# A change to a kernel

A Trainium2 kernel in Tile. Each change is traced through the code before it is run; then its result is given, and at the end why.

## The inputs

From the reference program:

~~~python
D_MODEL = 1024
BATCH = 1
SEQ = 256
DEPTH = 2
DEC_BATCH = 8
DEC_SEQ = 4
PAST_LEN = 2048
PAGE_SIZE = 128
N_MIXERS = 2
N_GDN_LAYERS = (DEPTH + 1) // 2
N_SSM_LAYERS = DEPTH // 2
CONV_WIDTH = 4
EPS = 1e-6
GDN_QK_HEADS = 8
GDN_V_HEADS = 16
GDN_HEAD_DIM = 128
GDN_QK_DIM = GDN_QK_HEADS * GDN_HEAD_DIM
GDN_V_DIM = GDN_V_HEADS * GDN_HEAD_DIM
GDN_CONV_DIM = 2 * GDN_QK_DIM + GDN_V_DIM
GDN_PROJ = GDN_CONV_DIM + GDN_V_DIM + 2 * GDN_V_HEADS
GDN_CHUNK = 64
SSM_D_INNER = 2 * D_MODEL
SSM_HEAD_DIM = 64
SSM_HEADS = SSM_D_INNER // SSM_HEAD_DIM
SSM_GROUPS = 4
SSM_STATE = 128
SSM_CONV_DIM = SSM_D_INNER + 2 * SSM_GROUPS * SSM_STATE
SSM_PROJ = SSM_D_INNER + SSM_CONV_DIM + SSM_HEADS
SSM_CHUNK = 64
FFN_HIDDEN = ((-(-8 * D_MODEL // 3) + 255) // 256) * 256
kernel_name = "hybrid_gdn_ssd_adaln_decode_step"
~~~

The reference program's inputs, by name, type and shape:

~~~text
x_prompt: float32 [1, 256, 1024]
x_sample: float32 [8, 4, 1024]
c_prompt: float32 [1, 1024]
c_sample: float32 [8, 1024]
state_gdn: float32 [1, 8, 16, 128, 128]
state_gdn_conv: float32 [1, 8, 3, 4096]
state_ssm: float32 [1, 8, 32, 64, 128]
state_ssm_conv: float32 [1, 8, 3, 3072]
w_mod: float32 [2, 1024, 6144]
b_mod: float32 [2, 6144]
norm_mix: float32 [2, 1024]
norm_ffn: float32 [2, 1024]
norm_final: float32 [1024]
gdn_w_in: float32 [1, 1024, 6176]
gdn_conv_w: float32 [1, 4, 4096]
gdn_a_log: float32 [1, 16]
gdn_dt_bias: float32 [1, 16]
gdn_norm: float32 [1, 128]
gdn_w_out: float32 [1, 2048, 1024]
ssm_w_in: float32 [1, 1024, 5152]
ssm_conv_w: float32 [1, 4, 3072]
ssm_conv_b: float32 [1, 3072]
ssm_a_log: float32 [1, 32]
ssm_dt_bias: float32 [1, 32]
ssm_d: float32 [1, 32]
ssm_norm: float32 [1, 2048]
ssm_w_out: float32 [1, 2048, 1024]
ffn_w_gate_up: float32 [2, 1024, 5632]
ffn_w_down: float32 [2, 2816, 1024]
~~~

## The kernel

This version passes the check below. Parts that the changes do not touch are left out, as marked.

~~~python
from contextlib import ExitStack
import concourse.bass as bass
import concourse.tile as tile
from concourse import mybir
from concourse._compat import with_exitstack
F32 = mybir.dt.float32
F32R = mybir.dt.float32r
I32 = mybir.dt.int32
AF = mybir.ActivationFunctionType
ALU = mybir.AluOpType
ADD, SUB, MUL, MIN, MAX = ALU.add, ALU.subtract, ALU.mult, ALU.min, ALU.max
P = 128
NP_ = 256
NS = 32
NT = NP_ + NS
NB = 8
DM = 1024
KD = DM // P
# ... lines 19 to 22 left out
def tile_hybrid_step(ctx: ExitStack, tc: tile.TileContext, I, O, dbg=None, stop=None):
    nc = tc.nc
    V, S, G, T, SY = nc.vector, nc.scalar, nc.gpsimd, nc.tensor, nc.sync
# ... lines 26 to 28 left out
    const = ctx.enter_context(tc.tile_pool(name="const", bufs=1))
# ... lines 30 to 32 left out
    pss = ctx.enter_context(tc.tile_pool(name="pss", bufs=1, space=bass.MemoryType.PSUM))
    dram = ctx.enter_context(tc.tile_pool(name="dram", bufs=1, space=bass.MemoryType.DRAM))
    def pm(shape, name, tag="f"):
        t = psm.tile([P, 512], F32, tag=tag, name=name)
        n = 1
        for s in shape[1:]:
            n *= s
        v = t[:shape[0], :n]
        if len(shape) == 3:
            v = v.rearrange("p (a b) -> p a b", a=shape[1])
        elif len(shape) == 4:
            v = v.rearrange("p (a b c) -> p a b c", a=shape[1], b=shape[2])
        return v
    def mm(out, lhsT, rhs, start=True, stop=True):
        T.matmul(out, lhsT=lhsT, rhs=rhs, start=start, stop=stop)
    def stt(out, a, s, b, o0, o1):
        V.scalar_tensor_tensor(out=out, in0=a, scalar=s, in1=b, op0=o0, op1=o1)
    def tt(out, a, b, op):
        V.tensor_tensor(out=out, in0=a, in1=b, op=op)
    def ts(out, a, s1, s2, o0, o1=ALU.bypass):
        V.tensor_scalar(out=out, in0=a, scalar1=s1, scalar2=s2, op0=o0, op1=o1)
    def act(out, a, f, bias=0.0, scale=1.0, accum=None):
        if accum is None:
            S.activation(out=out, in_=a, func=f, bias=bias, scale=scale)
        else:
            S.activation(out=out, in_=a, func=f, bias=bias, scale=scale, accum_out=accum)
    def cp(out, a):
        S.activation(out=out, in_=a, func=AF.Copy)
    ident = const.tile([P, P], F32, name="ident")
    ones = const.tile([P, P], F32, name="ones")
    triU = const.tile([P, P], F32, name="triU")
    mKQ = const.tile([P, 2, P], F32, name="mKQ")
    mS = const.tile([P, 2, P], F32, name="mS")
    lstS = const.tile([P, P], F32, name="lstS")
    strict32 = const.tile([P, 32], F32, name="strict32")
    eps = const.tile([P, 1], F32, name="eps")
    def sel(ap, pattern, base, cm, op=ALU.is_ge, fill=0.0):
        G.affine_select(out=ap, in_=ap, pattern=pattern, compare_op=op, fill=fill, base=base,
                        channel_multiplier=cm)
# ... lines 72 to 87 left out
    lastS = const.tile([P, P], F32, name="lastS")
# ... lines 89 to 94 left out
    hh = const.tile([P, KD, NT], F32R, name="hh")
    hl = const.tile([P, KD, NT], F32R, name="hl")
    vT = [const.tile([P, P], F32, name=f"vT{i}") for i in range(4)]
    csT = const.tile([P, KD, 32], F32, name="csT")
    with tc.tile_pool(name="boot", bufs=1) as bp:
# ... lines 100 to 107 left out
        xt = []
# ... lines 109 to 129 left out
        for i, (t, n) in enumerate(xt):
            for g in range(2):
                px = pm([P, 4, P], "px")
# ... lines 133 to 143 left out
    nwssm = vT[3][:, 0:16]
# ... lines 145 to 147 left out
    def raw_tile(name):
        return wp.tile([P, 1024], F32, tag="raw", name=name, bufs=4)
    def sqt(name):
        return wp.tile([P, NT], F32, tag="sq", name=name, bufs=3)
    def mod_steps(l, s, m):
# ... lines 153 to 163 left out
        pt = pm([P, 2, P], "pt")
# ... lines 165 to 178 left out
    def fill(n=1):
        while n > 0 and todo:
            try:
                next(todo[0])
                n -= 1
            except StopIteration:
                todo.pop(0)
# ... lines 186 to 188 left out
    class Norm:
        def add(self, k):
            if k == 0:
                self.ss = pm([P, NT], "ss", "m")
            sq = sqt("sq")
# ... lines 194 to 216 left out
    def residual(k, ps, gt):
        stt(x[:, k, 0:NP_], ps[:, 0:NP_], gt[:, k, 0:1], x[:, k, 0:NP_], MUL, ADD)
        u = wp.tile([P, NS], F32, tag="ru", name="ru", bufs=2)
        tt(u.rearrange("p (b t) -> p b t", t=4), ps[:, NP_:NT].rearrange("p (b t) -> p b t", t=4),
           gt[:, k, 1:9].unsqueeze(2).to_broadcast([P, NB, 4]), MUL)
        tt(x[:, k, NP_:NT], x[:, k, NP_:NT], u, ADD)
    def dense_chunk(ps, W, c0, k0, nk, nK, xh, xl):
        r = raw_tile("rw")
        n = nk * 256
        SY.dma_start(r[:, :n].rearrange("p (k c) -> p k c", c=256),
                     W[k0 * P:(k0 + nk) * P, c0:c0 + 256].rearrange("(k p) c -> p k c", p=P))
# ... lines 228 to 230 left out
        tt(wl[:, :n], r[:, :n], wh[:, :n].bitcast(F32), SUB)
        for m in range(2):
            for k in range(nk):
                o = k * 256 + m * P
                kk = k0 + k
                mm(ps[m], wh[:, o:o + P], xh[:, kk, :], start=(kk == 0), stop=False)
                mm(ps[m], wl[:, o:o + P], xh[:, kk, :], start=False, stop=False)
                mm(ps[m], wh[:, o:o + P], xl[:, kk, :], start=False, stop=(kk == nK - 1))
            yield
    def dense_g(ps, W, c0, nK, xh, xl):
        ps.extend(psd.tile([P, NT], F32, tag="d", name="pd") for _ in range(2))
        for k0 in range(0, nK, 4):
            yield from dense_chunk(ps, W, c0, k0, min(4, nK - k0), nK, xh, xl)
    def dense(W, c0, nK, xh, xl):
        ps = []
        for _ in dense_g(ps, W, c0, nK, xh, xl):
            pass
        return ps
    def weave(*work):
        work = [(g, n) for g, n in work if g is not None]
        top = max(n for _, n in work)
        done = [0] * len(work)
        for i in range(1, top + 1):
            for w, (g, n) in enumerate(work):
                while done[w] * top < i * n:
                    done[w] += 1
                    next(g, None)
# ... lines 258 to 263 stand in the diff
    def dense32(W, c0, xh, xl):
        ps = psd.tile([P, NT], F32, tag="d", name="pd")
        r = raw_tile("rw32")
        rv = r[:, :KD * 32].rearrange("p (k c) -> p k c", c=32)
        SY.dma_start(rv, W[:, c0:c0 + 32].rearrange("(k p) c -> p k c", p=P))
        wh = wp.tile([P, 1024], F32R, tag="wh", name="wh32", bufs=2)
        wl = wp.tile([P, 1024], F32R, tag="wl", name="wl32", bufs=2)
        G.memset(wh.bitcast(F32), 0.0)
        G.memset(wl.bitcast(F32), 0.0)
        whv = wh.rearrange("p (k c) -> p k c", c=P)
        wlv = wl.rearrange("p (k c) -> p k c", c=P)
        cp(whv[:, :, 0:32], rv)
        tt(wlv[:, :, 0:32], rv, whv[:, :, 0:32].bitcast(F32), SUB)
        for k in range(KD):
            mm(ps, whv[:, k, :], xh[:, k, :], start=(k == 0), stop=False)
            mm(ps, wlv[:, k, :], xh[:, k, :], start=False, stop=False)
            mm(ps, whv[:, k, :], xl[:, k, :], start=False, stop=(k == KD - 1))
        return ps
    def newton_rsqrt(sp, out, a, n, nm):
        y = sp.tile([P, n], F32, tag=nm + "y", name="ny")
        u = sp.tile([P, n], F32, tag=nm + "u", name="nu")
        ts(y.bitcast(I32), a.bitcast(I32), -0.5, 1597463007.0, MUL, ADD)
        for it in range(3):
            tt(u, y, y, MUL)
            stt(u, u, -0.5, a, MUL, MUL)
            stt(out if it == 2 else y, u, 1.5, y, ADD, MUL)
    def softplus(sp, y, n, nm):
        m = sp.tile([P, n], F32, tag=nm + "m", name="spm")
        e = sp.tile([P, n], F32, tag=nm + "e", name="spe")
        q = sp.tile([P, n], F32, tag=nm + "q", name="spq")
        p = sp.tile([P, n], F32, tag=nm + "p", name="spp")
        ts(m, y, 0.0, None, MAX)
        stt(e, y, -1.0, y, MUL, MIN)
        act(e, e, AF.Exp)
        ts(q, e, 2.0, None, ADD)
        V.reciprocal(out=q, in_=q)
        tt(e, e, q, MUL)
        tt(q, e, e, MUL)
        ts(p, q, 1.0 / 17.0, None, MUL)
        for k in range(7, 0, -1):
            stt(p, p, 1.0 / (2 * k + 1), q, ADD, MUL)
        stt(p, p, 1.0, e, ADD, MUL)
        stt(y, p, 2.0, m, MUL, ADD)
# ... lines 307 to 310 left out
    class Conv:
# ... lines 312 to 315 left out
        def group(self, g):
            sp = self.sp
            ht = sp.tile([24, 512], F32, tag="ht", name="ht", bufs=1)
# ... lines 319 to 325 left out
        def block(self, ps, c):
            sp, cw = self.sp, self.cw
# ... lines 328 to 355 left out
        def silu(a, out_p, out_s, split=False):
            src = a[:, 0:256]
            act(out_p, src.rearrange("p (c t) -> p c t", c=2) if split else src, AF.Silu)
            act(out_s.rearrange("p (b t) -> p b t", t=4), smp(a), AF.Silu)
# ... lines 360 to 366 left out
        for h2 in range(2):
# ... lines 368 to 376 left out
    def gdn(gt1, nrm):
        W = I["gdn_w_in"][0]
        gst = ExitStack()
        gp = gst.enter_context(tc.tile_pool(name="gp", bufs=1))
        sp = gst.enter_context(tc.tile_pool(name="gsp", bufs=2))
        pj = gst.enter_context(tc.tile_pool(name="gpj", bufs=16))
        pjt = lambda dt, n: pj.tile([P, 576], dt, tag="pj", name=n)
        dtb = gp.tile([P, 16], F32, name="dtb")
        nea = gp.tile([P, 16], F32, name="nea")
# ... lines 386 to 389 left out
        p0s = ExitStack()
        p0 = p0s.enter_context(tc.tile_pool(name="gp0", bufs=1))
# ... lines 392 to 415 left out
        pcu = pm([16, 256], "pcu")
        for c in range(2):
            mm(pcu[:, c * P:(c + 1) * P], g[:, c, :], triU)
        cumT = p0.tile([16, 256], F32, name="cumT")
        cp(cumT, pcu)
        pca = pm([4, P], "pca")
        mm(pca, gA, mS[:, 1, :])
        cumST = p0.tile([4, P], F32, name="cumST")
        cp(cumST, pca)
        cumd = dram.tile([16, 256], F32, name="cumd")
        cumq = dram.tile([4, 32, 32], F32, name="cumq")
        cumsd = dram.tile([4, P], F32, name="cumsd")
# ... lines 428 to 432 left out
        pcx = pm([P, 3, 16], "pcx")
# ... lines 434 to 437 left out
        cum = gp.tile([P, 2, 16], F32, name="cum")
# ... lines 439 to 441 left out
        cumA = gp.tile([P, 4], F32, name="cumA")
# ... lines 443 to 450 left out
        cbs = gp.tile([P, 4, P], F32, name="cbs")
        SY.dma_start(cbs, cumsd[:].partition_broadcast(P))
        plast = pm([P, 2, 16], "plast")
# ... lines 454 to 465 left out
        ss = gp.tile([P, 2, 18], F32, name="ssq")
# ... lines 467 to 479 left out
        cv = Conv(sp, cwg, I["state_gdn_conv"][0], 32, O[3][0, 0], O[7][0], False)
# ... lines 481 to 483 left out
        def z_pair(j):
            r, q = j // 4, j % 4
            ps = []
            yield from dense_g(ps, W, 4096 + j * 256, KD, hh, hl)
            zs = sp.tile([P, 2, 256], F32, tag="zs", name="zs", bufs=4)
            for e in range(2):
                act(zs[:, e, :], ps[e][:, 0:NP_], AF.Silu)
                act(zsm[:, r, e, q, :], ps[e][:, NP_:NT], AF.Silu)
            zss[j] = zs
            yield
# ... lines 494 to 523 left out
        def s0_products(r, kms):
            for xx in range(2):
                G.tensor_copy(kms[xx].rearrange("p (b y) -> p b y", y=132)[:, :, 0:128].rearrange(
                    "p b (q t) -> p b q t", q=4)[:, :, :, 0:4],
                    kqs[:, r, xx].rearrange("p q (b t) -> p b q t", t=4))
            pa = pss.tile([P, 2, 256], F32, tag="s", name="spa")
            for b in range(NB):
                s0 = raw_tile("s0")
                SY.dma_start(s0.rearrange("p (h v) -> p h v", h=8),
                             I["state_gdn"][0, b, 8 * r:8 * r + 8].rearrange("h k v -> k h v"))
                for xx in range(2):
                    for q in range(4):
                        mm(pa[32 * q:32 * q + 32, xx, :],
                           kms[xx][:, b * P + 32 * q:b * P + 32 * q + 32], s0[:, 256 * q:256 * q + 256],
                           start=(b == 0 and xx == 0), stop=(b == NB - 1 and xx == 1))
                yield
            cp(KSQ[:, r].rearrange("p x e v -> p x (e v)"), pa)
        with tc.tile_pool(name="gp1", bufs=1) as p1:
            Kt = p1.tile([P, 2, 8, P], F32, name="Kt")
            ksr = p1.tile([P, 8, NS], F32, name="ksr")
            D = p1.tile([P, 32, 32], F32, name="D")
# ... lines 545 to 602 left out
            for jj in range(31):
                n, w = 31 - jj, jj + 1
                tm = p1.tile([P, 256], F32, tag="ftm", name="ftm")
                tv = tm[:, 0:n * w].rearrange("p (i c) -> p i c", c=w)
# ... lines 607 to 611 left out
            kms = [p1.tile([P, 1056], F32, name=f"kms{xx}") for xx in range(2)]
# ... lines 613 to 627 left out
        p2 = gst.enter_context(tc.tile_pool(name="gp2", bufs=2))
        ogt = {}
        def c1(n):
            return p2.tile([P, 2, P], F32, tag="c1", name=n, bufs=3)
        def fac(n):
            return p2.tile([P, 2, 2, P], F32, tag=n, name=n)
# ... lines 634 to 639 left out
        def pre(j):
# ... lines 641 to 644 left out
            cb = p2.tile([P, 2, 2, P], F32, tag="cb", name="cb", bufs=1)
# ... lines 646 to 652 left out
            for c in range(2):
# ... lines 654 to 662 left out
                pt = pm([P, P], "pkt2")
# ... lines 664 to 686 left out
        def scan(j):
            vt, zs = vts.pop(j), zss.pop(j)
            PP, U, Kd = pres.pop(j)
            hs_ = lambda a, c, e: a[:, c, 2 * j + e:2 * j + e + 1]
# ... lines 691 to 753 left out
        def sample(r):
# ... lines 755 to 759 left out
            cb = cbs[:, 2 * r:2 * r + 2, :]
# ... lines 761 to 785 left out
            t2 = c1("ss")
# ... lines 787 to 789 left out
            tt(epA[:, r], t2, p, SUB)
            po = apply_n([cb[:, e, :] for e in range(2)], epA[:, r])
            yield
            tt(qo, po, qo, ADD)
            oss = p2.tile([P, 2], F32, tag="soss", name="soss")
            for e in range(2):
                act(junk, qo[:, e, :], AF.Square, accum=oss[:, e:e + 1])
            ts(oss, oss, rq2[:, 16 + r:17 + r], 1.0 / P, MUL, MUL)
            ts(oss, oss, EPS, None, ADD)
            rr = p2.tile([P, 2], F32, tag="srr", name="srr")
            newton_rsqrt(p2, rr, oss, 2, "n2")
            ts(rr, rr, rq[:, 16 + r:17 + r], None, MUL)
            pO = pm([P, 2, P], "spO")
            for e in range(2):
                ts(qo[:, e, :], qo[:, e, :], rr[:, e:e + 1], None, MUL)
                T.transpose(pO[:, e, :], qo[:, e, :], ident)
            yield
            zv = zsm[:, r].rearrange("p e q t -> p (e q t)")
            stt(zv, pO.rearrange("p e t -> p (e t)"), nwg, zv, MUL, MUL)
            yield
        def sample_out(r, qs):
            for q in qs:
                oh, ol = ogt[4 * r + q]
                og = zsm[:, r, :, q, :]
                cp(oh[:, :, NP_:NT], og)
                tt(ol[:, :, NP_:NT], og, oh[:, :, NP_:NT].bitcast(F32), SUB)
# ... lines 816 to 835 stand in the diff
                 (seq(v_pair(4), z_pair(4), mods(4)), 16),
# ... lines 837 to 845 stand in the diff
        if dbg is not None and "ogh" in dbg:
            for j in range(8):
                SY.dma_start(dbg["ogh"][:, 2 * j:2 * j + 2], ogt[j][0].bitcast(F32))
                SY.dma_start(dbg["ogl"][:, 2 * j:2 * j + 2], ogt[j][1].bitcast(F32))
        flush()
        run(proj)
        gst.close()
    def ffn(l, gt2, nrm, late):
        fst = ExitStack()
        fp = fst.enter_context(tc.tile_pool(name=f"ffn{l}", bufs=1))
        ah = fp.tile([P, KF, NT], F32R, name="ah")
        al = fp.tile([P, KF, NT], F32R, name="al")
        W, WD = I["ffn_w_gate_up"][l], I["ffn_w_down"][l]
        work = late(fst)
        for p_ in range(KF // 2):
            pg = dense(W, p_ * 256, KD, hh, hl)
            gs = []
            for m in range(2):
                t = fp.tile([P, NT], F32, tag="gs", name="gs", bufs=4)
                act(t, pg[m], AF.Silu)
                gs.append(t)
            pu = dense(W, FFN + p_ * 256, KD, hh, hl)
            for m in range(2):
                k = 2 * p_ + m
# ... lines 870 to 872 left out
                tt(al[:, k, :], t, ah[:, k, :].bitcast(F32), SUB)
            fill(2)
            for _ in range(2):
                next(work, None)
        flush()
        for _ in work:
            pass
        for _ in out_proj(WD, KF, ah, al, gt2, nrm):
            pass
        fst.close()
# ... lines 883 to 890 left out
    def late_gdn(fst):
        lp = fst.enter_context(tc.tile_pool(name="lateg", bufs=1))
# ... lines 893 to 897 left out
        for h2 in range(2):
# ... lines 899 to 901 left out
            pattern(lp, pk.rearrange("p a b -> p (a b)"), [KB[v][:, 512 * h2:512 * h2 + 512] for v in range(2)],
                    [(cK[:, v:v + 1], mK[:, v:v + 1]) for v in range(2)], 512, "lk")
        ddA = lp.tile([P, 4, P], F32, name="ddA")
        for i in range(4):
            ts(ddA[:, i, :], epA[:, i // 2, i % 2, :], bteA[:, i:i + 1], None, MUL)
        DB = lp.tile([P, 2, 4, 256], F32R, name="DB")
        for q in range(4):
            pd = pm([P, 512], "ld")
            mm(pd, selB[:, q, :], ddA.rearrange("p a b -> p (a b)"))
# ... lines 911 to 913 left out
        for b in range(NB):
            bq, v = b // 2, b % 2
            s = slice(32 * bq, 32 * bq + 32)
            for r in range(2):
                s0 = lp.tile([P, 1024], F32, tag="st", name="s0u", bufs=4)
                s0v = s0.rearrange("p (h v) -> p h v", h=8)
                SY.dma_start(s0v, I["state_gdn"][0, b, 8 * r:8 * r + 8].rearrange("h k v -> k h v"))
                for q2 in range(2):
                    pu = pm([P, 4, P], "lu")
                    for i in range(2):
                        q = 2 * q2 + i
                        mm(pu[:, 2 * i:2 * i + 2, :].rearrange("p e v -> p (e v)"),
                           KB[v][s, (4 * r + q) * P:(4 * r + q + 1) * P], DB[s, r, q, :])
                    for i in range(4):
                        h = 4 * q2 + i
                        stt(s0v[:, h, :], s0v[:, h, :], elS[:, 2 * r + h % 2, h // 2, b:b + 1], pu[:, i, :], MUL, ADD)
                SY.dma_start(O[6][0, b, 8 * r:8 * r + 8].rearrange("h k v -> k h v"), s0v)
                yield
    def ssm(gt1, nrm):
        W = I["ssm_w_in"][0]
        gst = ExitStack()
        gp = gst.enter_context(tc.tile_pool(name="sp0", bufs=1))
        yh = gp.tile([P, 16, NT], F32R, name="yh")
        yl = gp.tile([P, 16, NT], F32R, name="yl")
        dtb = gp.tile([P, 32], F32, name="sdtb")
# ... lines 939 to 1184 stand in the diff
            pass
        gst.close()
    def late_ssm(fst):
        lp = fst.enter_context(tc.tile_pool(name="lates", bufs=1))
        bB = lp.tile([P, 4, P], F32, name="bB")
        G.tensor_copy(bB.rearrange("p j (b s t) -> p (j b) s t", s=4, t=4),
                      BCs[:, 0].rearrange("p q (b t) -> p (q b) t", t=4).unsqueeze(2).to_broadcast([P, 32, 4, 4]))
        pk = pm([P, 4, P], "lb")
        for i in range(4):
            T.transpose(pk[:, i, :], bB[:, i, :], ident)
        BB = lp.tile([P, 4, 2, P], F32R, name="BB")
        pattern(lp, pk.rearrange("p a b -> p (a b)"), [BB[:, :, v, :] for v in range(2)],
                [(cK[:, v:v + 1], mK[:, v:v + 1]) for v in range(2)], 512, "lb",
                lambda a: a.rearrange("p (g n) -> p g n", g=4))
        XB = lp.tile([P, 4, 512], F32R, name="XB")
        for g in range(4):
            xB = lp.tile([P, 4, P], F32, tag="xB", name="xB", bufs=2)
            for s_ in range(4):
                G.tensor_copy(xB.rearrange("p k (b s t) -> p k b s t", s=4, t=4)[:, :, :, s_, :],
                              xsA[:, :, g, :].rearrange("p k (b t) -> p k b t", t=4))
            px = pm([P, 8, 64], "lx")
            for k in range(4):
                T.transpose(px[:, 2 * k:2 * k + 2, :].rearrange("p a b -> p (a b)"), xB[:, k, :], ident)
            xw = lp.tile([P, 8, 64], F32, tag="xw", name="xw", bufs=2)
            tt(xw, px, dtwB[:, 8 * g:8 * g + 8].unsqueeze(2).to_broadcast([P, 8, 64]), MUL)
            pattern(lp, xw.rearrange("p a b -> p (a b)"), [XB[:, g, :]], [(cD, pat[:, 1:2])], 512, "lx")
        yield
        for bq in range(4):
            s = slice(32 * bq, 32 * bq + 32)
            for h2 in range(2):
                hv = []
                for v in range(2):
                    t = lp.tile([P, 1024], F32, tag="st", name="h0u", bufs=4).rearrange("p (k n) -> p k n", k=8)
                    SY.dma_start(t, I["state_ssm"][0, 2 * bq + v, 16 * h2:16 * h2 + 16].rearrange(
                        "(k e) p n -> (e p) k n", e=2))
                    hv.append(t)
                for k2 in range(4):
                    pu = pm([P, 2, 2, P], "lsu")
                    for i in range(2):
                        k = 2 * k2 + i
                        g, pp = 2 * h2 + k // 4, k % 4
                        mm(pu[:, i].rearrange("p v n -> p (v n)"), XB[s, g, pp * P:(pp + 1) * P],
                           BB[s, g].rearrange("p v n -> p (v n)"))
                    for i in range(2):
                        k = 2 * k2 + i
                        g, pp = 2 * h2 + k // 4, k % 4
# ... lines 1231 to 1250 left out
    c2 = ctx.enter_context(tc.tile_pool(name="const2", bufs=1))
# ... lines 1252 to 1260 left out
    with tc.tile_pool(name="boot2", bufs=1) as bp:
# ... lines 1262 to 1278 left out
    xsA = c2.tile([P, 4, 4, NS], F32, name="xsA")
    dtwB = c2.tile([P, 32], F32, name="dtwB")
    elP = c2.tile([P, 4, 32], F32, name="elP")
    BCs = c2.tile([P, 2, 4, NS], F32, name="BCs")
# ... lines 1283 to 1304 left out
    with tc.tile_pool(name="fin", bufs=1) as fp:
# ... lines 1306 to 1309 left out
        for i, n in enumerate((P, P, NS)):
            yt = fp.tile([P, DM], F32, name="yt", tag="yt", bufs=3)
            for g in range(2):
                p_ = pm([P, 4, P], "py")
# ... lines 1314 to 1327 left out
def kernel(**inputs):
# ... lines 1329 to 1334 left out
    arrays, I, O = {}, {}, []
    for name in _INS:
        a = _np.ascontiguousarray(inputs[name])
        arrays[f"in_{name}_dram"] = a
        I[name] = nc.dram_tensor(f"in_{name}_dram", a.shape, _mybir.dt.from_np(a.dtype), kind="ExternalInput").ap()
    for i, shape in enumerate(_OUTS):
        O.append(nc.dram_tensor(f"out_{i}_dram", shape, _mybir.dt.float32, kind="ExternalOutput").ap())
# ... lines 1342 to 1345 left out
~~~

## The check

Each version is built for the chip and then run in the instruction-level simulator with its race detector on. The run must end, and the outputs must be finite and agree with the reference within bounds. A version can fail by a data race, a semaphore race, a deadlock, NaN or inf, wrong values, a read of memory that it has not written, or a refusal by the build. The simulator fills memory that was never written with NaN and refuses most reads of bytes that still belong to an earlier tile. Tile gives a tile its slot at its first write; tiles of one tag take their slots in the order in which the code first writes them, while other ready work may be reordered; a deadlock over slots is found when the kernel is built.

## Change 1, to the kernel above

~~~diff
--- before.py
+++ after.py
@@ -258,6 +258,14 @@
         for g, _ in work:
             for _ in g:
                 pass
+    def take(g, n):
+        for _ in range(n):
+            next(g, None)
+            yield
+    def mods(n):
+        for _ in range(n):
+            fill(1)
+            yield
     def chain_gens(*gens):
         for g in gens:
             yield from g
@@ -816,20 +824,12 @@
             yield
         def seq(*g):
             return chain_gens(*g)
-        def mods(n):
-            for _ in range(n):
-                fill(1)
-                yield
         class OV:
             def __init__(self, i):
                 self.i = i
             def __getitem__(self, k):
                 return ogt[k[1] // 2][self.i][:, k[1] % 2, :]
         proj = out_proj(I["gdn_w_out"][0], 16, OV(0), OV(1), gt1, nrm)
-        def some(g, n):
-            for _ in range(n):
-                next(g)
-                yield
         run = lambda g: [None for _ in g]
         run(pre(0))
         fills = [(seq(v_pair(2), mods(8), v_pair(3)), 22),
@@ -837,9 +837,9 @@
                  (seq(v_pair(5), z_pair(5), mods(4)), 16),
                  (seq(v_pair(6), mods(2), z_pair(6)), 14),
                  (seq(sample(0), v_pair(7), mods(2), sample_out(0, range(4))), 21),
-                 (seq(z_pair(7), some(proj, 8), mods(4)), 17),
+                 (seq(z_pair(7), take(proj, 8), mods(4)), 17),
                  (seq(sample(1), mods(4), sample_out(1, range(2))), 14),
-                 (seq(some(proj, 4), mods(8), sample_out(1, range(2, 3))), 13)]
+                 (seq(take(proj, 4), mods(8), sample_out(1, range(2, 3))), 13)]
         for j in range(8):
             weave((scan(j), 14), (pre(j + 1) if j < 7 else None, 13), fills[j])
         run(sample_out(1, range(3, 4)))
@@ -939,246 +939,291 @@
         nea = gp.tile([P, 32], F32, name="snea")
         SY.dma_start(dtb, I["ssm_dt_bias"][0].partition_broadcast(P))
         SY.dma_start(nea, I["ssm_a_log"][0].partition_broadcast(P))
-        act(nea, nea, AF.Exp)
-        ts(nea, nea, -1.0, None, MUL)
         Dp = gp.tile([P, 16], F32, name="Dp")
         for e in range(2):
             SY.dma_start(Dp[64 * e:64 * e + 64],
                          I["ssm_d"][0].rearrange("(k e) -> e k", e=2)[e].partition_broadcast(64))
-        p0s = ExitStack()
-        p0 = p0s.enter_context(tc.tile_pool(name="ssp0", bufs=1))
-        pdt = dense32(W, 5120, hh, hl)
-        dtT = p0.tile([32, 512], F32, name="dtT")
-        cp(dtT[:, 0:NP_], pdt[0:32, 0:NP_])
-        cp(dtT[:, 256:384].rearrange("p (q t) -> p q t", q=4),
-           pdt[0:32, NP_:NT].unsqueeze(1).to_broadcast([32, 4, NS]))
-        cp(dtT[:, 384:512].rearrange("p (b s t) -> p b s t", s=4, t=4),
-           pdt[0:32, NP_:NT].rearrange("p (b t) -> p b t", t=4).unsqueeze(2).to_broadcast([32, NB, 4, 4]))
-        ptd = pm([P, 4, 32], "ptd")
-        for i in range(4):
-            T.transpose(ptd[:, i, :], dtT[:, i * P:(i + 1) * P], ident[:32, :32])
+        BC = gp.tile([P, 8, NP_], F32, name="BC")
+        Bt = gp.tile([P, 2, 4, P], F32, name="Bt")
+        zsA = gp.tile([P, 4, 4, NS], F32, name="zsA")
         dt = gp.tile([P, 4, 32], F32, name="dt")
-        tt(dt, ptd, dtb.unsqueeze(1).to_broadcast([P, 4, 32]), ADD)
-        softplus(p0, dt.rearrange("p a b -> p (a b)"), 128, "ss")
         la = gp.tile([P, 4, 32], F32, name="la")
-        tt(la, dt, nea.unsqueeze(1).to_broadcast([P, 4, 32]), MUL)
         laA = gp.tile([P, 8], F32, name="laA")
         dtA = gp.tile([P, 8], F32, name="dtA")
-        for q in range(4):
-            s = slice(32 * q, 32 * q + 32)
-            V.tensor_copy(laA[s], la[s, 2, 8 * q:8 * q + 8])
-            V.tensor_copy(dtA[s], dt[s, 2, 8 * q:8 * q + 8])
-        pcu = pm([32, 256], "spcu")
-        for c in range(2):
-            mm(pcu[:, c * P:(c + 1) * P], la[:, c, :], triU)
-        cumT = p0.tile([32, 256], F32, name="scumT")
-        cp(cumT, pcu)
-        pca = pm([8, P], "spca")
-        mm(pca, laA, mS[:, 1, :])
-        cumST = p0.tile([8, P], F32, name="scumST")
-        cp(cumST, pca)
-        els = p0.tile([8, 32], F32, name="els")
-        act(els, cumST[:, 3:P:4], AF.Exp)
+        cum = gp.tile([P, 2, 32], F32, name="scum")
+        cumA = gp.tile([P, 8], F32, name="scumA")
+        te = gp.tile([P, 2, 32], F32, name="te")
+        c01 = gp.tile([P, 32], F32, name="c01")
+        EyS = gp.tile([P, 4, P], F32, name="EyS")
+        yoff = gp.tile([P, 4, 4, NS], F32, name="yoff")
+        cbs = gp.tile([P, 8, P], F32, name="scbs")
+        sp = gst.enter_context(tc.tile_pool(name="sp1", bufs=2))
         cumd = dram.tile([32, 256], F32, name="scumd")
         cumsd = dram.tile([8, P], F32, name="scumsd")
         eld = dram.tile([8, 32], F32, name="eld")
-        SY.dma_start(cumd, cumT)
-        SY.dma_start(cumsd, cumST)
-        SY.dma_start(eld, els)
-        for e in range(2):
-            SY.dma_start(elP[64 * e:64 * e + 64],
-                         eld.rearrange("(k e) x -> e k x", e=2)[e].partition_broadcast(64))
-        pcx = pm([P, 4, 32], "spcx")
-        for c in range(2):
-            T.transpose(pcx[:, c, :], cumT[:, c * P:(c + 1) * P], ident[:32, :32])
-        T.transpose(pcx[:, 2, 0:8], cumST, ident[:8, :8])
-        mm(pcx[:, 3, :], lstS, la[:, 3, :])
-        cum = gp.tile([P, 2, 32], F32, name="scum")
-        V.tensor_copy(cum, pcx[:, 0:2, :])
-        cumA = gp.tile([P, 8], F32, name="scumA")
-        V.tensor_copy(cumA, pcx[:, 2, 0:8])
-        act(dtwB, pcx[:, 3, :], AF.Exp)
-        tt(dtwB, dtwB, dt[:, 3, :], MUL)
-        ecA = gp.tile([P, 8], F32, name="ecA")
-        act(ecA, cumA, AF.Exp)
-        plast = pm([P, 2, 32], "splast")
-        mm(plast.rearrange("p c h -> p (c h)"), lastS, cum.rearrange("p c h -> p (c h)"))
-        te = gp.tile([P, 2, 32], F32, name="te")
-        tt(te, plast, cum, SUB)
-        nb01 = gp.tile([P, 32], F32, name="nb01")
-        V.tensor_copy(nb01, te[:, 0, :])
-        tt(te[:, 0, :], te[:, 0, :], plast[:, 1, :], ADD)
-        act(te, te, AF.Exp)
-        p0s.close()
-        sps = ExitStack()
-        sp = sps.enter_context(tc.tile_pool(name="sp1", bufs=2))
+        f2 = lambda a: a.rearrange("p a b -> p (a b)")
+        f3 = lambda a: a.rearrange("p a b c -> p (a b c)")
+        def half_tile(name):
+            return sp.tile([P, 4 * 384], F32, tag="sD", name=name)
+        def decays():
+            act(nea, nea, AF.Exp)
+            ts(nea, nea, -1.0, None, MUL)
+            pdt = dense32(W, 5120, hh, hl)
+            base, at_ = half_tile("dt0"), [0]
+            class Carve:
+                @staticmethod
+                def tile(shape, dtype=F32, tag=None, name=None):
+                    o = at_[0]
+                    at_[0] += shape[1]
+                    return base[0:shape[0], o:o + shape[1]]
+            dtT = Carve.tile([32, 512])
+            cp(dtT[:, 0:NP_], pdt[0:32, 0:NP_])
+            cp(dtT[:, 256:384].rearrange("p (q t) -> p q t", q=4),
+               pdt[0:32, NP_:NT].unsqueeze(1).to_broadcast([32, 4, NS]))
+            cp(dtT[:, 384:512].rearrange("p (b s t) -> p b s t", s=4, t=4),
+               pdt[0:32, NP_:NT].rearrange("p (b t) -> p b t", t=4).unsqueeze(2).to_broadcast([32, NB, 4, 4]))
+            yield
+            ptd = pm([P, 4, 32], "ptd", "m")
+            for i in range(4):
+                T.transpose(ptd[:, i, :], dtT[:, i * P:(i + 1) * P], ident[:32, :32])
+            tt(dt, ptd, dtb.unsqueeze(1).to_broadcast([P, 4, 32]), ADD)
+            softplus(Carve, f2(dt), 128, "ss")
+            tt(la, dt, nea.unsqueeze(1).to_broadcast([P, 4, 32]), MUL)
+            for q in range(4):
+                s = slice(32 * q, 32 * q + 32)
+                V.tensor_copy(laA[s], la[s, 2, 8 * q:8 * q + 8])
+                V.tensor_copy(dtA[s], dt[s, 2, 8 * q:8 * q + 8])
+            yield
+            pcu = pm([32, 256], "spcu", "m")
+            for c in range(2):
+                mm(pcu[:, c * P:(c + 1) * P], la[:, c, :], triU)
+            cumT = Carve.tile([32, 256])
+            cp(cumT, pcu)
+            SY.dma_start(cumd, cumT)
+            pca = pm([8, P], "spca", "m")
+            mm(pca, laA, mS[:, 1, :])
+            cumST = Carve.tile([8, P])
+            cp(cumST, pca)
+            SY.dma_start(cumsd, cumST)
+            els = Carve.tile([8, 32])
+            act(els, cumST[:, 3:P:4], AF.Exp)
+            SY.dma_start(eld, els)
+            yield
+            for e in range(2):
+                SY.dma_start(elP[64 * e:64 * e + 64],
+                             eld.rearrange("(k e) x -> e k x", e=2)[e].partition_broadcast(64))
+                SY.dma_start(EyS[64 * e:64 * e + 64],
+                             cumsd.rearrange("(k e) x -> e k x", e=2)[e].partition_broadcast(64))
+            SY.dma_start(cbs, cumsd[:].partition_broadcast(P))
+            pcx = pm([P, 4, 32], "spcx", "m")
+            for c in range(2):
+                T.transpose(pcx[:, c, :], cumT[:, c * P:(c + 1) * P], ident[:32, :32])
+            T.transpose(pcx[:, 2, 0:8], cumST, ident[:8, :8])
+            mm(pcx[:, 3, :], lstS, la[:, 3, :])
+            V.tensor_copy(cum, pcx[:, 0:2, :])
+            V.tensor_copy(cumA, pcx[:, 2, 0:8])
+            act(dtwB, pcx[:, 3, :], AF.Exp)
+            tt(dtwB, dtwB, dt[:, 3, :], MUL)
+            yield
+            plast = pm([P, 2, 32], "splast", "m")
+            mm(f2(plast), lastS, f2(cum))
+            tt(te, plast, cum, SUB)
+            ts(c01, te[:, 0, :], -1.0, None, MUL)
+            tt(te[:, 0, :], te[:, 0, :], plast[:, 1, :], ADD)
+            act(te, te, AF.Exp)
+            yield
+            for i in range(8):
+                ts(cbs[:, i, :], cbs[:, i, :], cumA[:, i:i + 1], 0.0, SUB, MIN)
+            act(cbs, cbs, AF.Exp)
+            act(EyS, EyS, AF.Exp)
+            yield
         cv = Conv(sp, cws, I["state_ssm_conv"][0], 24, O[5][0, 0], O[9][0], True)
-        BC = gp.tile([P, 8, NP_], F32, name="BC")
-        Bt = gp.tile([P, 2, 4, P], F32, name="Bt")
-        for p_ in range(4):
-            ps = dense(W, 4096 + p_ * 256, KD, hh, hl)
+        def bc_pair(p_):
+            ps = []
+            yield from dense_g(ps, W, 4096 + p_ * 256, KD, hh, hl)
             for m in range(2):
                 k = 2 * p_ + m
                 at = cv.block(ps[m], 16 + k)
                 Conv.silu(at, BC[:, k, :], BCs[:, k // 4, k % 4, :])
+                yield
             if p_ < 2:
                 pb = pm([P, 2, 2, P], "pbt")
                 for m in range(2):
                     for c in range(2):
                         T.transpose(pb[:, c, m, :], BC[:, 2 * p_ + m, c * P:(c + 1) * P], ident)
                 V.tensor_copy(Bt[:, :, 2 * p_:2 * p_ + 2, :], pb)
-        zsA = gp.tile([P, 4, 4, NS], F32, name="zsA")
-        for g in range(4):
-            xf = sp.tile([P, 4, NP_], F32, tag="xf", name="xf")
-            zf = sp.tile([P, 4, NP_], F32, tag="zf", name="zf")
-            xt = sp.tile([P, 2, 4, P], F32, tag="xt", name="xt")
-            for h2 in range(2):
-                ps = dense(W, 2048 + (4 * g + 2 * h2) * P, KD, hh, hl)
-                px = pm([P, 2, 2, P], "pxt")
-                for m in range(2):
-                    pp = 2 * h2 + m
-                    at = cv.block(ps[m], 4 * g + pp)
-                    Conv.silu(at, xf[:, pp, :], xsA[:, pp, g, :])
-                    for c in range(2):
-                        T.transpose(px[:, c, m, :], xf[:, pp, c * P:(c + 1) * P], ident)
-                hs_ = 8 * g + 4 * h2
+                yield
+        xfs, zfs, xts, Ds = {}, {}, {}, {}
+        def x_pair(g, h2):
+            if h2 == 0:
+                xfs[g] = sp.tile([P, 4, NP_], F32, tag="xf", name="xf")
+                xts[g] = sp.tile([P, 2, 4, P], F32, tag="xt", name="xt")
+            xf, xt = xfs[g], xts[g]
+            ps = []
+            yield from dense_g(ps, W, 2048 + (4 * g + 2 * h2) * P, KD, hh, hl)
+            for m in range(2):
+                pp = 2 * h2 + m
+                at = cv.block(ps[m], 4 * g + pp)
+                Conv.silu(at, xf[:, pp, :], xsA[:, pp, g, :])
+                yield
+            px = pm([P, 2, 2, P], "pxt")
+            for m in range(2):
                 for c in range(2):
-                    tt(xt[:, c, 2 * h2:2 * h2 + 2, :].rearrange("p k (e y) -> p (k e) y", e=2),
-                       px[:, c].rearrange("p k (e y) -> p (k e) y", e=2),
-                       dt[:, c, hs_:hs_ + 4].unsqueeze(2).to_broadcast([P, 4, 64]), MUL)
-                fill(1)
-            for h2 in range(2):
-                ps = dense(W, (4 * g + 2 * h2) * P, KD, hh, hl)
-                for m in range(2):
-                    pp = 2 * h2 + m
-                    act(zf[:, pp, :], ps[m][:, 0:NP_], AF.Silu)
-                    act(zsA[:, pp, g, :], ps[m][:, NP_:NT], AF.Silu)
-                fill(1)
-            CBm = sp.tile([P, 3, P], F32, tag="CBm", name="CBm")
-            pcb = pm([P, 3, P], "pcb")
-            mm(pcb[:, 0:2, :].rearrange("p a b -> p (a b)"), BC[:, g, 0:P], BC[:, 4 + g, :])
+                    T.transpose(px[:, c, m, :], xf[:, 2 * h2 + m, c * P:(c + 1) * P], ident)
+            hs_ = 8 * g + 4 * h2
+            for c in range(2):
+                tt(xt[:, c, 2 * h2:2 * h2 + 2, :].rearrange("p k (e y) -> p (k e) y", e=2),
+                   px[:, c].rearrange("p k (e y) -> p (k e) y", e=2),
+                   dt[:, c, hs_:hs_ + 4].unsqueeze(2).to_broadcast([P, 4, 64]), MUL)
+            yield
+        def z_pair(g, h2):
+            ps = []
+            yield from dense_g(ps, W, (4 * g + 2 * h2) * P, KD, hh, hl)
+            zf = sp.tile([P, 2, NP_], F32, tag="zf", name="zf", bufs=3)
+            for m in range(2):
+                act(zf[:, m, :], ps[m][:, 0:NP_], AF.Silu)
+                act(zsA[:, 2 * h2 + m, g, :], ps[m][:, NP_:NT], AF.Silu)
+            zfs[g, h2] = zf
+            yield
+        def prep(g, hf):
+            D = half_tile("D").rearrange("p (h x) -> p h x", h=4)
+            for p2 in range(2):
+                h0 = 8 * g + 4 * hf + 2 * p2
+                cb = sp.tile([P, 2, NP_], F32, tag="scb", name="scb")
+                SY.dma_start(cb, cumd[h0:h0 + 2, :].partition_broadcast(P))
+                for e in range(2):
+                    h, d = h0 + e, D[:, 2 * p2 + e, :]
+                    for i, (c, b_) in enumerate(((0, cum[:, 0, h:h + 1]), (1, c01[:, h:h + 1]), (1, cum[:, 1, h:h + 1]))):
+                        act(d[:, i * P:(i + 1) * P], cb[:, e, c * P:(c + 1) * P], AF.Relu, bias=b_, scale=-1.0)
+            yield
+            act(D, D, AF.Exp, scale=-1.0)
+            Ds[g, hf] = D
+            yield
+        def core(g):
+            xf, xt = xfs.pop(g), xts.pop(g)
+            CBm = sp.tile([P, 3, P], F32, tag="CBm", name="CBm", bufs=1)
+            pcb = pm([P, 3, P], "pcb", "m")
+            mm(f2(pcb[:, 0:2, :]), BC[:, g, 0:P], BC[:, 4 + g, :])
             mm(pcb[:, 2, :], BC[:, g, P:NP_], BC[:, 4 + g, P:NP_])
+            yield
             tt(CBm[:, 0:3:2, :], pcb[:, 0:3:2, :], triU.unsqueeze(1).to_broadcast([P, 2, P]), MUL)
             V.tensor_copy(CBm[:, 1, :], pcb[:, 1, :])
-            CBf = CBm.rearrange("p a b -> p (a b)")
             pn = None
             for pp in range(4):
-                cb = sp.tile([P, 2, NP_], F32, tag="scb", name="scb")
-                SY.dma_start(cb, cumd[8 * g + 2 * pp:8 * g + 2 * pp + 2, :].partition_broadcast(P))
-                D = sp.tile([P, 2, 384], F32, tag="sD", name="sDm", bufs=3)
-                for e in range(2):
-                    h = 8 * g + 2 * pp + e
-                    act(D[:, e, 0:P], cb[:, e, 0:P], AF.Relu, bias=cum[:, 0, h:h + 1], scale=-1.0)
-                    act(D[:, e, 2 * P:], cb[:, e, P:2 * P], AF.Relu, bias=cum[:, 1, h:h + 1], scale=-1.0)
-                    act(D[:, e, P:2 * P], cb[:, e, P:2 * P], AF.Exp, bias=nb01[:, h:h + 1])
-                Dd = D.rearrange("p e (c i) -> p e c i", c=3)[:, :, 0:3:2, :]
-                act(Dd, Dd, AF.Exp, scale=-1.0)
-                tt(D, D, CBf.unsqueeze(1).to_broadcast([P, 2, 384]), MUL)
-                py = pm([P, NP_], "py")
+                D = Ds[g, pp // 2][:, 2 * (pp % 2):2 * (pp % 2) + 2, :]
+                tt(D, D, f2(CBm).unsqueeze(1).to_broadcast([P, 2, 384]), MUL)
+                py = pm([P, NP_], "py", "m")
                 for e in range(2):
                     s = slice(64 * e, 64 * e + 64)
                     mm(py[s, :], xt[:, 0, pp, s], D[:, e, 0:256], stop=False)
                 for e in range(2):
                     s = slice(64 * e, 64 * e + 64)
                     mm(py[s, P:], xt[:, 1, pp, s], D[:, e, 256:384], start=False)
+                yield
                 blk = 4 * g + pp
                 stt(xf[:, pp, :], xf[:, pp, :], Dp[:, blk:blk + 1], py, MUL, ADD)
-                tt(xf[:, pp, :], xf[:, pp, :], zf[:, pp, :], MUL)
+                tt(xf[:, pp, :], xf[:, pp, :], zfs[g, pp // 2][:, pp % 2, :], MUL)
                 sq = sqt("ssq")
                 act(sq[:, 0:NP_], xf[:, pp, :], AF.Square)
                 if pp == 0:
-                    pn = pm([P, NP_], "spn")
+                    pn = pm([P, NP_], "spn", "m")
                 mm(pn, ones, sq[:, 0:NP_], start=(pp == 0), stop=(pp == 3))
+                yield
+            xv = xt.rearrange("p c k (e y) -> p c (k e) y", e=2)
+            for c in range(2):
+                tt(xv[:, c], xv[:, c], te[:, c, 8 * g:8 * g + 8].unsqueeze(2).to_broadcast([P, 8, 64]), MUL)
             r = sp.tile([P, NP_], F32, tag="srs", name="srs", bufs=1)
             act(r, pn, AF.Ln, bias=eps, scale=1.0 / 512)
             act(r, r, AF.Exp, scale=-0.5)
+            pst = pm([P, 4, P], "pst", "m")
+            for pp in range(4):
+                for c in range(2):
+                    mm(pst[:, pp, :], xt[:, c, pp, :], Bt[:, c, g, :], start=(c == 0), stop=(c == 1))
+                yield
+            so = sp.tile([P, 4, P], F32, tag="so", name="so", bufs=1)
+            cp(so, pst)
+            SY.dma_start(O[4][0, 0, 8 * g:8 * g + 8].rearrange("(k e) p n -> (e p) k n", e=2), so)
             for pp in range(4):
                 blk = 4 * g + pp
                 stt(xf[:, pp, :], xf[:, pp, :], nwssm[:, blk:blk + 1], r, MUL, MUL)
                 cp(yh[:, blk, 0:NP_], xf[:, pp, :])
                 tt(yl[:, blk, 0:NP_], xf[:, pp, :], yh[:, blk, 0:NP_].bitcast(F32), SUB)
-            xv = xt.rearrange("p c k (e y) -> p c (k e) y", e=2)
-            for c in range(2):
-                tt(xv[:, c], xv[:, c], te[:, c, 8 * g:8 * g + 8].unsqueeze(2).to_broadcast([P, 8, 64]), MUL)
-            pst = pm([P, 4, P], "pst")
+                yield
+        def s0_products():
+            for b in range(NB):
+                pyo = None
+                for h2 in range(2):
+                    h0 = raw_tile("h0")
+                    SY.dma_start(h0.rearrange("p (k n) -> p k n", k=8),
+                                 I["state_ssm"][0, b, 16 * h2:16 * h2 + 16].rearrange("(k e) p n -> (e p) k n", e=2))
+                    if h2 == 0:
+                        pyo = pss.tile([P, 16, 4], F32, tag="s", name="pyo")
+                    for gi in range(2):
+                        g = 2 * h2 + gi
+                        pt = pm([P, 4, P], "pht")
+                        for k in range(4):
+                            o = (4 * gi + k) * P
+                            T.transpose(pt[:, k, :], h0[:, o:o + P], ident)
+                        ht = sp.tile([P, 512], F32, tag="hT", name="hT")
+                        if gi == 0:
+                            cp(ht, f2(pt))
+                        else:
+                            V.tensor_copy(ht, f2(pt))
+                        for k in range(4):
+                            mm(pyo[:, 4 * g + k, :], ht[:, k * P:(k + 1) * P], BCs[:, 1, g, 4 * b:4 * b + 4])
+                        yield
+                tv = lambda a: a[:, :, :, 4 * b:4 * b + 4]
+                tt(tv(yoff), pyo.rearrange("p (g k) t -> p k g t", k=4),
+                   tv(EyS.rearrange("p k (g t) -> p k g t", g=4)), MUL)
+        kg = lambda a: a.rearrange("p (g k) -> p k g", k=4).unsqueeze(3).to_broadcast([P, 4, 4, NS])
+        def sample():
+            pcb = pm([P, P], "apcb")
+            mm(pcb, f2(BCs[:, 0]), f2(BCs[:, 1]))
+            CBA = sp.tile([P, P], F32, tag="CBA", name="CBA", bufs=1)
+            tt(CBA, pcb, mS[:, 1, :], MUL)
+            for i in range(8):
+                stt(cbs[:, i, :], cbs[:, i, :], dtA[:, i:i + 1], CBA, MUL, MUL)
+            pxa = pm([P, 4, P], "pxa")
             for pp in range(4):
-                for c in range(2):
-                    mm(pst[:, pp, :], xt[:, c, pp, :], Bt[:, c, g, :], start=(c == 0), stop=(c == 1))
-            so = sp.tile([P, 4, P], F32, tag="so", name="so", bufs=1)
-            cp(so, pst)
-            SY.dma_start(O[4][0, 0, 8 * g:8 * g + 8].rearrange("(k e) p n -> (e p) k n", e=2), so)
-        f2 = lambda a: a.rearrange("p a b -> p (a b)")
-        sps.close()
-        s2 = gst.enter_context(tc.tile_pool(name="sp2", bufs=1))
-        pcb = pm([P, P], "apcb")
-        mm(pcb, f2(BCs[:, 0]), f2(BCs[:, 1]))
-        CBA = s2.tile([P, P], F32, name="CBA")
-        tt(CBA, pcb, mS[:, 1, :], MUL)
-        cbs = s2.tile([P, 8, P], F32, name="scbs")
-        SY.dma_start(cbs, cumsd[:].partition_broadcast(P))
-        for i in range(8):
-            ts(cbs[:, i, :], cbs[:, i, :], cumA[:, i:i + 1], 0.0, SUB, MIN)
-        act(cbs, cbs, AF.Exp)
-        for i in range(8):
-            stt(cbs[:, i, :], cbs[:, i, :], dtA[:, i:i + 1], CBA, MUL, MUL)
-        pxa = pm([P, 4, P], "pxa")
-        for pp in range(4):
-            T.transpose(pxa[:, pp, :], f2(xsA[:, pp]), ident)
-        xtA = s2.tile([P, 512], F32, name="xtA")
-        cp(xtA, f2(pxa))
-        kms = s2.tile([P, 1056], F32, name="skms")
-        G.memset(kms, 0.0)
-        G.tensor_copy(kms.rearrange("p (b y) -> p b y", y=132)[:, :, 0:128].rearrange(
-            "p b (q t) -> p b q t", q=4)[:, :, :, 0:4], BCs[:, 1].rearrange("p q (b t) -> p b q t", t=4))
-        pyo = pss.tile([P, 512], F32, tag="s", name="pyo")
-        for b in range(NB):
-            for h2 in range(2):
-                h0 = raw_tile("h0")
-                SY.dma_start(h0.rearrange("p (k n) -> p k n", k=8),
-                             I["state_ssm"][0, b, 16 * h2:16 * h2 + 16].rearrange("(k e) p n -> (e p) k n", e=2))
-                for gi in range(2):
-                    g = 2 * h2 + gi
-                    pt = pm([P, 4, P], "pht")
-                    for k in range(4):
-                        o = (4 * gi + k) * P
-                        T.transpose(pt[:, k, :], h0[:, o:o + P], ident)
-                    ht = s2.tile([P, 512], F32, tag="hT", name="hT", bufs=3)
-                    if gi == 0:
-                        cp(ht, f2(pt))
-                    else:
-                        V.tensor_copy(ht, f2(pt))
-                    mm(pyo[32 * g:32 * g + 32, :], kms[:, b * P + 32 * g:b * P + 32 * g + 32], ht,
-                       start=(b == 0), stop=(b == NB - 1))
-        py = pm([P, 512], "apy")
-        for i in range(8):
-            mm(py[:, 64 * i:64 * i + 64], cbs[:, i, :], xtA[:, 64 * i:64 * i + 64])
-        yA = s2.tile([P, 512], F32, name="yA")
-        tt(yA.rearrange("p (h y) -> p h y", h=8), pyo.rearrange("p (h y) -> p h y", h=8),
-           ecA.unsqueeze(2).to_broadcast([P, 8, 64]), MUL)
-        tt(yA, yA, py, ADD)
-        pyT = pm([P, 4, P], "pyT")
-        for pp in range(4):
-            T.transpose(pyT[:, pp, :], yA[:, pp * P:(pp + 1) * P], ident)
-        y1 = s2.tile([P, 4, 4, NS], F32, name="y1s")
-        kg = lambda a: a.rearrange("p (g k) -> p k g", k=4).unsqueeze(3).to_broadcast([P, 4, 4, NS])
-        y1f = y1.rearrange("p k g t -> p (k g t)")
-        tt(y1, xsA, kg(Dp), MUL)
-        tt(y1f, y1f, f2(pyT), ADD)
-        tt(y1f, y1f, zsA.rearrange("p k g t -> p (k g t)"), MUL)
-        sq = s2.tile([P, 4, P], F32, name="sqs")
-        act(f2(sq), y1f, AF.Square)
-        pn = pm([P, P], "apn")
-        for pp in range(4):
-            mm(pn, ones, sq[:, pp, :], start=(pp == 0), stop=(pp == 3))
-        r = s2.tile([P, P], F32, name="ars")
-        act(r, pn, AF.Ln, bias=eps, scale=1.0 / 512)
-        act(r, r, AF.Exp, scale=-0.5)
-        tt(y1, y1, kg(nwssm), MUL)
-        y1k = y1.rearrange("p k g t -> p k (g t)")
-        tt(y1k, y1k, r.unsqueeze(1).to_broadcast([P, 4, P]), MUL)
-        yv = lambda a: a[:, :, NP_:NT].rearrange("p (g k) t -> p k g t", k=4)
-        cp(yv(yh), y1)
-        tt(yv(yl), y1, yv(yh).bitcast(F32), SUB)
+                T.transpose(pxa[:, pp, :], f2(xsA[:, pp]), ident)
+            xtA = sp.tile([P, 512], F32, tag="hT", name="xtA")
+            cp(xtA, f2(pxa))
+            yield
+            y1 = yoff
+            tt(xsD := sp.tile([P, 4, 4, NS], F32, tag="so", name="xsD", bufs=1), xsA, kg(Dp), MUL)
+            tt(f3(y1), f3(y1), f3(xsD), ADD)
+            py = pm([P, 4, P], "apy")
+            for i in range(8):
+                pp, e = i // 2, i % 2
+                mm(py[64 * e:64 * e + 64, pp, :], xtA[:, 64 * i:64 * i + 64], cbs[:, i, :])
+            yield
+            tt(f3(y1), f3(y1), f2(py), ADD)
+            tt(f3(y1), f3(y1), f3(zsA), MUL)
+            sq = sp.tile([P, 4, P], F32, tag="hT", name="sqs")
+            act(f2(sq), f3(y1), AF.Square)
+            pn = pm([P, P], "apn")
+            for pp in range(4):
+                mm(pn, ones, sq[:, pp, :], start=(pp == 0), stop=(pp == 3))
+            yield
+            r = sqt("ars")[:, 0:P]
+            act(r, pn, AF.Ln, bias=eps, scale=1.0 / 512)
+            act(r, r, AF.Exp, scale=-0.5)
+            tt(y1, y1, kg(nwssm), MUL)
+            y1k = y1.rearrange("p k g t -> p k (g t)")
+            tt(y1k, y1k, r.unsqueeze(1).to_broadcast([P, 4, P]), MUL)
+            yv = lambda a: a[:, :, NP_:NT].rearrange("p (g k) t -> p k g t", k=4)
+            cp(yv(yh), y1)
+            tt(yv(yl), y1, yv(yh).bitcast(F32), SUB)
+            yield
+        s0 = s0_products()
+        seq = chain_gens
+        weave((decays(), 6), (seq(*[bc_pair(p_) for p_ in range(4)]), 26))
+        weave((seq(x_pair(0, 0), x_pair(0, 1), z_pair(0, 0)), 19), (seq(prep(0, 0), prep(0, 1)), 4), (mods(8), 8))
+        for g in range(3):
+            weave((core(g), 17),
+                  (seq(z_pair(g, 1), x_pair(g + 1, 0), x_pair(g + 1, 1), z_pair(g + 1, 0)), 24),
+                  (seq(prep(g + 1, 0), prep(g + 1, 1)), 4), (take(s0, 8), 8), (mods(8), 8))
+        weave((core(3), 17), (seq(z_pair(3, 1), take(s0, 8), sample()), 17))
         dump("yh", yh.bitcast(F32)); dump("yl", yl.bitcast(F32))
         flush()
         for _ in out_proj(I["ssm_w_out"][0], 16, yh, yl, gt1, nrm):
~~~

### Trace

1. The hunks, in order.
 - Hunk 1 lifts `take` and `mods` to outer level. `take` calls `next(g, None)`.
 - Hunks 2 and 3 remove `mods` and `some` from `gdn` and put `take(proj, ...)` there.
 - Hunk 4 rewrites `ssm`. It allocates `BC`, `Bt`, `zsA`, `dt`, `cum`, `te`, `c01`, `EyS`, `yoff` and `cbs` in `gp`, and opens pool `sp1`.
 - It adds the generator `decays`, with `Carve` over one `sD` tile and PSUM tag `m`.
 - It adds `bc_pair`, `x_pair` and `z_pair` (tag `d`), plus `prep` (tags `scb`, `sD`) and `core`.
 - It adds `s0_products` (`raw`, `hT`, PSUM `s`, writes `yoff`) and `sample` (reads `yoff`).
 - The schedule is a row of `weave` calls.

2. `take` against `some`. Both advance once and then yield. In `gdn` the counts 8 and 4 stay. The only difference is that an exhausted generator is silent. `mods` has the same body. Nothing changes in `gdn`.

3. Does `Carve` overrun its base? The base holds 4*384 = 1536 columns. `dtT` takes 0..511, the four softplus tiles of 128 reach 1024, `cumT` reaches 1280, `cumST` 1408 and `els` 1440. That fits. `softplus` calls `sp.tile([P, n], F32, tag=..., name=...)`, which the static method accepts. Each carved range is written (`cp`, `ts`, `stt`, `act`) before it is read.

4. Does a consumer run ahead of `decays`? The first weave gives `decays` 6 steps, matching its 6 yields. `bc_pair` gives 4+2+1 = 7, 7, 6, 6 = 26. It reads neither `dt` nor `cum`. `x_pair` reads `dt` and `prep` reads `cum`, `c01` and `cumd` only in the second weave, after the drain of the first. `cumd` is written by `SY.dma_start(cumd, cumT)` and read through tracked tiles.

5. Decay sign in `prep`. For the middle block, Relu of `-cb + c01` is followed by Exp with scale -1. Here `c01` = -(last0 - cum0) = cum0 - last0, so the result is exp(-(cum0 - last0 - cb1)). The old form was exp(cb1 + last0 - cum0). They are equal when the argument is not positive, as for a decay. `EyS` has rows (k e) on partitions 64e.. and columns (g t), which fits `pyo` with (e p) on partitions.

6. The main weave, g = 0. `core` yields 1 + 8 + 4 + 4 = 17. The dense sequence is `z_pair` 5, `x_pair` 7, 7, `z_pair` 5, which is 24. `prep` twice is 4. Does `core` read `zfs[g, 1]` before it exists? The read falls in step 7 of `core`. That step needs 6*24 < 17i, so i = 9, when 8 dense steps are done and `z_pair(g, 1)` needed 5. In the last weave both sides have 17 and the dense side has done 6. The key exists.

7. Slots of `sD` (2). `prep(g+1, 0)` is woven in at i = 1, while `D(g, 0)` still has readers in `core(g)` at pp = 0 and 1. Is this a cycle? Those readers need `CBm`, `xt`, `zfs[g, 0]` and PSUM `m`, and none of them is produced by the blocked Relu. Its tag order holds back only later `sD` tiles and their `scb` loads. The release therefore comes. Of `zf`, three slots hold (g,0), (g,1) and (g+1,0); (g+1,1) comes in the next weave, after `core(g)` is traced. The buffer count of tag `m` is in left-out lines.

8. `s0_products`, PSUM side. `pyo` is [P, 16, 4], 256 bytes, in one bank. Each matmul is a whole group (start and stop both true). By the Trainium skill's page on PSUM, `first_mm` clears bits and not data, so columns finished earlier keep their values. The per-batch `tt` has one PSUM input and one SBUF input, which is legal.

9. `s0_products`, step count. The `yield` stands inside `for gi in range(2)`, and `tt(tv(yoff), ...)` stands after the `h2` loop, inside `for b`.
 - For b = 0, yields 1 to 4 come first, and the `tt` for columns 0..3 of `yoff` is traced only by call 5, which goes on to yield 5.
 - For b = 3, yields are 13..16 and the `tt` comes with call 17.
 - For b = 7, yields are 29..32 and the `tt` for columns 28..31 needs call 33.

10. Who makes call 33? `take(s0, 8)` appears in the weaves for g = 0, 1 and 2, giving 24 calls, and once in the last weave, reaching 32. Can the drain in `weave` add one? It runs `for _ in g: pass` over the `take` generator. After its eighth yield the range is exhausted, so it ends without another `next(s0)`. `chain_gens` does `yield from` on `take` and then enters `sample()`. No printed line touches `s0` afterwards: `dump`, `flush` and `out_proj` follow.

11. Does anything else write `yoff[:, :, :, 28:32]`? `yoff` is only allocated, with no memset. `y1 = yoff` and the first use is `tt(f3(y1), f3(y1), f3(xsD), ADD)`, which reads all 512 columns as an input. Only b = 0..6 have been written, so columns 28..31 of each (k, g), 64 elements per partition, hold whatever the bytes held. `gp` opens after the `gdn` and FFN pools were closed, so those bytes are either an earlier tile's or unwritten. The read is on every schedule, since the write instruction is never traced.

12. Remaining places. `sample` uses `hT` (2 slots) for `xtA` and `sqs`, each with short lives. `so` is reused for `xsD` with one slot: in order with `core(3)`'s `so`, whichever is traced first is released by its DMA or by the add. `cbs` is written in `decays` and multiplied by `CBA` in `sample`. The `py[64 * e:...]` matmuls write disjoint partitions and columns as whole groups. The `Ln` and `Exp` reads are of written tiles.

13. Weighing. The slot order of `sD` and the unseen count of tag `m` are only possible concerns, and no cycle follows from the printed lines. The missing 33rd advance is certain: batch 7's part of `yoff` is read by `sample` without a write. The forecast is a refused read of unwritten or stale bytes, met before any of them reaches the outputs.

Verdict before the run: it reads memory that it has not written, or goes out of bounds (chance of passing: 4 in 100).

### Result

The version read memory that it had not written, or went out of bounds.

~~~text
RuntimeError: Attempt to read data for sbuf tensor yoff_8130 (id: 1114) accessed memory that's potentially conflicting with
  - kB_5551 (line 893, id: 808)
~~~

## Trying a fix

Steps 9 to 11 found it: `yoff_8130` is the `yoff` whose columns 28..31 `sample` reads unwritten, and `kB_5551` (line 893, in left-out lines) still owns bytes there. A ninth call in the last `take(s0, 8)` supplies call 33; no other `take` cuts off work.

~~~diff
--- before.py
+++ after.py
@@ -1224,5 +1224,5 @@
                   (seq(z_pair(g, 1), x_pair(g + 1, 0), x_pair(g + 1, 1), z_pair(g + 1, 0)), 24),
                   (seq(prep(g + 1, 0), prep(g + 1, 1)), 4), (take(s0, 8), 8), (mods(8), 8))
-        weave((core(3), 17), (seq(z_pair(3, 1), take(s0, 8), sample()), 17))
+        weave((core(3), 17), (seq(z_pair(3, 1), take(s0, 9), sample()), 18))
         dump("yh", yh.bitcast(F32)); dump("yl", yl.bitcast(F32))
         flush()
~~~

Call 33 traces the multiply into columns 28..31 before `sample()` starts, and the exhausted generator is absorbed by `next(g, None)`. The side then has 5 + 9 + 4 = 18 steps. `core(3)` still reads `zfs[3, 1]` at its step 7, at i = 7, after six steps of that side. No tile is added. The remaining risk is a wrong value or race in the rewritten `ssm` that the refused read hid. Chance of passing: 82 in 100.

The patched version passed the check.

The run confirms that one more advance of `s0` ends the failure, and the rewritten `ssm` agrees with the reference within bounds; the patched version was not run on a chip. The patch cures the fault: it issues the missing write to `yoff` and gives up no part of the change. The new weight 18 only paces the weave.

## Why change 1 failed

The rule that decides the case is that a tile's bytes must be written through that tile before they are read: the simulator refuses most reads of bytes that are unwritten or still belong to an earlier tile. A generator's trailing statements are traced only when something advances it past its last `yield`.

Before the change this could not arise: the loop over `b` was straight code, and one `tt` after it read the whole of `pyo` into `yA`. The change made the write to `yoff` one per batch and left the last one to a caller that counts.

A chip would be harmed too: stale data would replace the state term of the last decode batch and flow into `yh` and `yl`.

The trace in hindsight. Steps 9 to 11 decided the case, and they hold. Step 11 left open whether the bytes were unwritten or an earlier tile's; the message settles it for an earlier tile. Steps 7 and 13 left the buffer count of tag `m` to left-out lines and kept `sD` slot order as a possible concern. The patched version keeps both unchanged and builds, so neither gave a deadlock there.

To carry over. When work is moved into a generator advanced a fixed number of times, count the statements after its last `yield`: they need one advance more than the number of yields, or a drain of the generator itself and not only of its `take` wrapper.
